# Second-layer attention: score and exp handshake split into 512-column halves, probability residual moved to GpSimd, softmax reciprocal spread over the key tiles

A Trainium2 kernel in raw Bass, reviewed for correctness before it was run.

## The reference

~~~python
import math
import jax, jax.numpy as jnp
from jax import lax
import numpy as np
D_MODEL = 1024
BATCH = 1
SEQ = 1024
DEPTH = 2
GRID_W = 64
CTX_LEN = 256
EPS = 1e-6
Q_BLOCK = 128
ROPE_THETA = 10000.0
F32 = jnp.float32
POOL_WINDOWS = (2, 4, 8, 16)
POOL_GROUP = D_MODEL // 8
POOL_WIDTH = POOL_GROUP * len(POOL_WINDOWS)
DIFF_HEADS = 4
DIFF_HEAD_DIM = 64
DIFF_V_DIM = 2 * DIFF_HEAD_DIM
DIFF_QK_WIDTH = DIFF_HEADS * 2 * DIFF_HEAD_DIM
DIFF_WIDTH = DIFF_HEADS * DIFF_V_DIM
AB_IN_WIDTH = POOL_WIDTH + 2 * DIFF_QK_WIDTH + DIFF_WIDTH
AB_OUT_WIDTH = POOL_WIDTH + DIFF_WIDTH
MLA_HEADS = 16
MLA_NOPE = 64
MLA_ROPE = 32
MLA_QK = MLA_NOPE + MLA_ROPE
MLA_V = 64
MLA_Q_RANK = 384
MLA_KV_RANK = 256
FFN_HIDDEN = -(-(8 * D_MODEL) // (3 * 256)) * 256
N_AB = (DEPTH + 1) // 2
N_MLA = DEPTH // 2
kernel_name = "hybrid_pool_diffattn_mla_prefix_dit"
def rmsnorm(x, g):
    xf = x.astype(F32)
    y = xf * lax.rsqrt(jnp.mean(xf * xf, axis=-1, keepdims=True) + EPS)
    return (y * g.astype(F32)).astype(x.dtype)
def adaln(cond, w, b):
    m = jax.nn.silu(cond) @ w + b
    return jnp.split(m, 6, axis=-1)
def modulate(h, shift, scale):
    return h * (1.0 + scale) + shift
def axial_rope(rows, rot_dim):
    n_freq = rot_dim // 4
    freqs = ROPE_THETA ** (-jnp.arange(n_freq, dtype=F32) / n_freq)
    row = jnp.repeat(jnp.arange(rows, dtype=F32), GRID_W)
    col = jnp.tile(jnp.arange(GRID_W, dtype=F32), rows)
    ang = jnp.concatenate([row[:, None] * freqs, col[:, None] * freqs], axis=-1)
    return jnp.cos(ang), jnp.sin(ang)
def apply_rope(x, cos, sin):
    shp = (cos.shape[0],) + (1,) * (x.ndim - 3) + (cos.shape[1],)
    cs, sn = cos.reshape(shp), sin.reshape(shp)
    xf = x.astype(F32)
    half = x.shape[-1] // 2
    x1, x2 = xf[..., :half], xf[..., half:]
    return jnp.concatenate([x1 * cs - x2 * sn, x1 * sn + x2 * cs], axis=-1).astype(x.dtype)
def sweep_query_blocks(core, q, *kv):
    b, n = q.shape[:2]
    nb = n // Q_BLOCK
    qb = jnp.moveaxis(q.reshape((b, nb, Q_BLOCK) + q.shape[2:]), 1, 0)
    o = lax.map(lambda qi: core(qi, *kv), qb)
    return jnp.moveaxis(o, 0, 1).reshape((b, n) + o.shape[3:])
def attn_core(q, k, v, scale):
    s = jnp.einsum('bqhd,bkhd->bhqk', q.astype(F32), k.astype(F32)) * scale
    p = jax.nn.softmax(s, axis=-1)
    return jnp.einsum('bhqk,bkhe->bqhe', p, v.astype(F32)).astype(v.dtype)
def diff_attn_core(q, k, v, lam, scale):
    s = jnp.einsum('bqhjd,bkhjd->bhjqk', q.astype(F32), k.astype(F32)) * scale
    p = jax.nn.softmax(s, axis=-1)
    pd = p[:, :, 0] - lam * p[:, :, 1]
    return jnp.einsum('bhqk,bkhe->bqhe', pd, v.astype(F32)).astype(v.dtype)
def multiscale_pool(u, pool_w, pool_scale):
    b, n, _ = u.shape
    uf = u.astype(F32)
    cs = jnp.concatenate([jnp.zeros((b, 1, POOL_WIDTH), F32), jnp.cumsum(uf, axis=1)], axis=1)
    t = jnp.arange(n)
    outs = []
    for g, w in enumerate(POOL_WINDOWS):
        lo = jnp.clip(t - w // 2, 0, n)
        hi = jnp.clip(t - w // 2 + w, 0, n)
        sl = slice(g * POOL_GROUP, (g + 1) * POOL_GROUP)
        csg = cs[:, :, sl]
        mean = (csg[:, hi] - csg[:, lo]) / (hi - lo).astype(F32)[None, :, None]
        outs.append(mean - uf[:, :, sl])
    d = jnp.stack(outs, axis=2)
    y = jnp.einsum('blgc,gce->blge', d, pool_w.astype(F32)).reshape(b, n, POOL_WIDTH)
    return (y * pool_scale.astype(F32)).astype(u.dtype)
def pool_diff_mixer(a_lat, a_ctx, w_in, w_out, pool_w, pool_scale, q_g, k_g,
                    lq1, lk1, lq2, lk2, subln_g, lam_init, cos, sin, need_ctx):
    def project(a):
        b, n, _ = a.shape
        p = a @ w_in
        u, q, k, v = jnp.split(p, [POOL_WIDTH, POOL_WIDTH + DIFF_QK_WIDTH,
                                   POOL_WIDTH + 2 * DIFF_QK_WIDTH], axis=-1)
        q = rmsnorm(q.reshape(b, n, DIFF_HEADS, 2, DIFF_HEAD_DIM), q_g)
        k = rmsnorm(k.reshape(b, n, DIFF_HEADS, 2, DIFF_HEAD_DIM), k_g)
        v = v.reshape(b, n, DIFF_HEADS, DIFF_V_DIM)
        return u, q, k, v
    lam = (jnp.exp(jnp.sum(lq1.astype(F32) * lk1.astype(F32)))
           - jnp.exp(jnp.sum(lq2.astype(F32) * lk2.astype(F32))) + lam_init)
    scale = DIFF_HEAD_DIM ** -0.5
    def finish(u, o):
        b, n, _ = u.shape
        o = rmsnorm(o, subln_g) * (1.0 - lam_init)
        mixed = jnp.concatenate([multiscale_pool(u, pool_w, pool_scale),
                                 o.reshape(b, n, DIFF_WIDTH).astype(u.dtype)], axis=-1)
        return mixed @ w_out
    u_l, q_l, k_l, v_l = project(a_lat)
    u_c, q_c, k_c, v_c = project(a_ctx)
    q_l = apply_rope(q_l, cos, sin)
    k_l = apply_rope(k_l, cos, sin)
    k_all = jnp.concatenate([k_c, k_l], axis=1)
    v_all = jnp.concatenate([v_c, v_l], axis=1)
    o_l = sweep_query_blocks(lambda qi, kk, vv: diff_attn_core(qi, kk, vv, lam, scale), q_l, k_all, v_all)
    out_l = finish(u_l, o_l)
    out_c = None
    if need_ctx:
        out_c = finish(u_c, diff_attn_core(q_c, k_c, v_c, lam, scale))
    return out_l, out_c
def mla_mixer(a_lat, a_ctx, w_dq, q_lat_g, w_uq, w_dkv, kv_lat_g, w_ukv,
              q_g, k_g, w_out, cos, sin, need_ctx):
    def keys_values(a):
        b, n, _ = a.shape
        ckv = a @ w_dkv
        c_kv = rmsnorm(ckv[..., :MLA_KV_RANK], kv_lat_g)
        k_rope = ckv[..., MLA_KV_RANK:]
        kvh = (c_kv @ w_ukv).reshape(b, n, MLA_HEADS, MLA_NOPE + MLA_V)
        k = jnp.concatenate([kvh[..., :MLA_NOPE],
                             jnp.broadcast_to(k_rope[:, :, None, :], (b, n, MLA_HEADS, MLA_ROPE))], axis=-1)
        return rmsnorm(k, k_g), kvh[..., MLA_NOPE:]
    def queries(a):
        b, n, _ = a.shape
        q = (rmsnorm(a @ w_dq, q_lat_g) @ w_uq).reshape(b, n, MLA_HEADS, MLA_QK)
        return rmsnorm(q, q_g)
    def rope_tail(t):
        return jnp.concatenate([t[..., :MLA_NOPE], apply_rope(t[..., MLA_NOPE:], cos, sin)], axis=-1)
    scale = MLA_QK ** -0.5
    k_l, v_l = keys_values(a_lat)
    k_c, v_c = keys_values(a_ctx)
    q_l = rope_tail(queries(a_lat))
    k_l = rope_tail(k_l)
    k_all = jnp.concatenate([k_c, k_l], axis=1)
    v_all = jnp.concatenate([v_c, v_l], axis=1)
    b, n, _ = a_lat.shape
    o_l = sweep_query_blocks(lambda qi, kk, vv: attn_core(qi, kk, vv, scale), q_l, k_all, v_all)
    out_l = o_l.reshape(b, n, MLA_HEADS * MLA_V) @ w_out
    out_c = None
    if need_ctx:
        o_c = attn_core(queries(a_ctx), k_c, v_c, scale)
        out_c = o_c.reshape(a_ctx.shape[0], a_ctx.shape[1], MLA_HEADS * MLA_V) @ w_out
    return out_l, out_c
def swiglu(a, wg, wu, wd):
    return (jax.nn.silu(a @ wg) * (a @ wu)) @ wd
def setup_inputs(seed: int = 0) -> dict:
    key = jax.random.key(seed)
    ks = iter(jax.random.split(key, 48))
    def nrm(shape, scale):
        return jax.random.normal(next(ks), shape, F32) * scale
    def gain(shape):
        return 1.0 + 0.1 * jax.random.normal(next(ks), shape, F32)
    D = D_MODEL
    return {
        "x": nrm((BATCH, SEQ, D), 1.0),
        "c": nrm((BATCH, D), 1.0),
        "ctx": nrm((BATCH, CTX_LEN, D), 1.0),
        "c_ctx": nrm((D,), 1.0),
        "mod_w": nrm((DEPTH, D, 6 * D), 0.5 * D ** -0.5),
        "mod_b": nrm((DEPTH, 6 * D), 0.02),
        "norm_mix_g": gain((DEPTH, D)),
        "norm_ffn_g": gain((DEPTH, D)),
        "ffn_w_gate": nrm((DEPTH, D, FFN_HIDDEN), D ** -0.5),
        "ffn_w_up": nrm((DEPTH, D, FFN_HIDDEN), D ** -0.5),
        "ffn_w_down": nrm((DEPTH, FFN_HIDDEN, D), FFN_HIDDEN ** -0.5),
        "ab_w_in": nrm((N_AB, D, AB_IN_WIDTH), D ** -0.5),
        "ab_w_out": nrm((N_AB, AB_OUT_WIDTH, D), AB_OUT_WIDTH ** -0.5),
        "pool_w": nrm((N_AB, len(POOL_WINDOWS), POOL_GROUP, POOL_GROUP), POOL_GROUP ** -0.5),
        "pool_scale": gain((N_AB, POOL_WIDTH)),
        "diff_q_norm_g": gain((N_AB, DIFF_HEAD_DIM)),
        "diff_k_norm_g": gain((N_AB, DIFF_HEAD_DIM)),
        "diff_lam_q1": nrm((N_AB, DIFF_HEAD_DIM), 0.1),
        "diff_lam_k1": nrm((N_AB, DIFF_HEAD_DIM), 0.1),
        "diff_lam_q2": nrm((N_AB, DIFF_HEAD_DIM), 0.1),
        "diff_lam_k2": nrm((N_AB, DIFF_HEAD_DIM), 0.1),
        "diff_subln_g": gain((N_AB, DIFF_V_DIM)),
        "mla_w_dq": nrm((N_MLA, D, MLA_Q_RANK), D ** -0.5),
        "mla_q_lat_g": gain((N_MLA, MLA_Q_RANK)),
        "mla_w_uq": nrm((N_MLA, MLA_Q_RANK, MLA_HEADS * MLA_QK), MLA_Q_RANK ** -0.5),
        "mla_w_dkv": nrm((N_MLA, D, MLA_KV_RANK + MLA_ROPE), D ** -0.5),
        "mla_kv_lat_g": gain((N_MLA, MLA_KV_RANK)),
        "mla_w_ukv": nrm((N_MLA, MLA_KV_RANK, MLA_HEADS * (MLA_NOPE + MLA_V)), MLA_KV_RANK ** -0.5),
        "mla_q_norm_g": gain((N_MLA, MLA_QK)),
        "mla_k_norm_g": gain((N_MLA, MLA_QK)),
        "mla_w_out": nrm((N_MLA, MLA_HEADS * MLA_V, D), (MLA_HEADS * MLA_V) ** -0.5),
    }
def reference(x, c, ctx, c_ctx, mod_w, mod_b, norm_mix_g, norm_ffn_g,
              ffn_w_gate, ffn_w_up, ffn_w_down,
              ab_w_in, ab_w_out, pool_w, pool_scale, diff_q_norm_g, diff_k_norm_g,
              diff_lam_q1, diff_lam_k1, diff_lam_q2, diff_lam_k2, diff_subln_g,
              mla_w_dq, mla_q_lat_g, mla_w_uq, mla_w_dkv, mla_kv_lat_g, mla_w_ukv,
              mla_q_norm_g, mla_k_norm_g, mla_w_out):
    n_lat = x.shape[1]
    rows = n_lat // GRID_W
    cos_d, sin_d = axial_rope(rows, DIFF_HEAD_DIM)
    cos_m, sin_m = axial_rope(rows, MLA_ROPE)
    h, hc = x, ctx
    for layer in range(DEPTH):
        last = layer == DEPTH - 1
        sh1, sc1, g1, sh2, sc2, g2 = adaln(c, mod_w[layer], mod_b[layer])
        csh1, csc1, cg1, csh2, csc2, cg2 = adaln(c_ctx, mod_w[layer], mod_b[layer])
        a_lat = modulate(rmsnorm(h, norm_mix_g[layer]), sh1[:, None], sc1[:, None])
        a_ctx = modulate(rmsnorm(hc, norm_mix_g[layer]), csh1, csc1)
        if layer % 2 == 0:
            i = layer // 2
            lam_init = 0.8 - 0.6 * math.exp(-0.3 * layer)
            m_lat, m_ctx = pool_diff_mixer(
                a_lat, a_ctx, ab_w_in[i], ab_w_out[i], pool_w[i], pool_scale[i],
                diff_q_norm_g[i], diff_k_norm_g[i], diff_lam_q1[i], diff_lam_k1[i],
                diff_lam_q2[i], diff_lam_k2[i], diff_subln_g[i], lam_init,
                cos_d, sin_d, not last)
        else:
            i = layer // 2
            m_lat, m_ctx = mla_mixer(
                a_lat, a_ctx, mla_w_dq[i], mla_q_lat_g[i], mla_w_uq[i], mla_w_dkv[i],
                mla_kv_lat_g[i], mla_w_ukv[i], mla_q_norm_g[i], mla_k_norm_g[i],
                mla_w_out[i], cos_m, sin_m, not last)
        h = h + g1[:, None] * m_lat
        f_lat = modulate(rmsnorm(h, norm_ffn_g[layer]), sh2[:, None], sc2[:, None])
        h = h + g2[:, None] * swiglu(f_lat, ffn_w_gate[layer], ffn_w_up[layer], ffn_w_down[layer])
        if not last:
            hc = hc + cg1 * m_ctx
            f_ctx = modulate(rmsnorm(hc, norm_ffn_g[layer]), csh2, csc2)
            hc = hc + cg2 * swiglu(f_ctx, ffn_w_gate[layer], ffn_w_up[layer], ffn_w_down[layer])
    return h
_drawn_inputs = setup_inputs
def setup_inputs(seed=0):
    import zlib
    import numpy as np
    out = dict(_drawn_inputs(seed))
    spreads = {}
    factors = {'ctx': 3.127,
     'pool_scale': 2.993,
     'diff_q_norm_g': 8.0,
     'diff_k_norm_g': 8.0,
     'diff_lam_q1': 8.0,
     'diff_lam_k1': 8.0,
     'diff_lam_q2': 8.0,
     'diff_lam_k2': 8.0,
     'diff_subln_g': 3.046,
     'mla_w_dq': 2.669,
     'mla_q_lat_g': 8.0,
     'mla_kv_lat_g': 7.003,
     'mla_q_norm_g': 8.0,
     'mla_k_norm_g': 8.0}
    for name, (base, spread) in spreads.items():
        noise = np.random.default_rng([zlib.crc32(name.encode()), seed]).standard_normal(out[name].shape)
        drawn = base * np.exp(spread * noise) if base else spread * noise
        out[name] = __import__('jax').numpy.asarray(drawn.astype(out[name].dtype))
    for name, factor in factors.items():
        out[name] = (out[name] * factor).astype(out[name].dtype)
    return out
~~~

## The kernel before

This version passed the check below.

Parts that the change does not touch are left out, as marked.

~~~python
from contextlib import ExitStack
import numpy as np
import concourse.bass as bass
from concourse import mybir
F32 = mybir.dt.float32
F32R = mybir.dt.float32r
ALU = mybir.AluOpType
ACT = mybir.ActivationFunctionType
AX = mybir.AxisListType
D = 1024
KT = D // 128
LAT, CTX = 1024, 256
T = LAT + CTX
DEPTH = 2
EPS = 1e-6
GRID_W = 64
HEADS0, HD0 = 4, 64
VD0 = 2 * HD0
HEADS1, NOPE, ROPE, VD1 = 16, 64, 32, 64
QK1 = NOPE + ROPE
Q_RANK, KV_RANK = 384, 256
HIDDEN = 2816
HT = HIDDEN // 128
WINDOWS = (2, 4, 8, 16)
PAD = 16
LAM_INIT = 0.8 - 0.6
BANK = 512
CHUNKS = ((0, 512), (512, 512), (1024, 256))
RANGES = ((0, LAT, 0), (LAT, T, 1))
TT = T // 128
QT = LAT // 128
VEC = {}
# ... lines 33 to 40 left out
NVEC = _vec_columns()
# ... lines 42 to 55 left out
RING = 3
class Env:
# ... lines 58 to 60 left out
    def sbuf(self, ctx):
        return lambda name, shape, dt: ctx.enter_context(self.nc.sbuf_tensor(name, shape, dt))
    def phase(self, ctx):
        for h in self.clearing:
            self.nc.release_semaphore(h)
        self.clearing, self.live = self.live, []
        def sem(name):
            self.live.append(self.nc.alloc_semaphore(name=name))
# ... lines 69 to 110 left out
def modulation(e, mod_w):
    nc = e.nc
    with ExitStack() as ctx:
# ... lines 114 to 124 left out
        with nc.Block() as block:
# ... lines 126 to 141 left out
            def _(act):
# ... lines 143 to 146 left out
                act.wait_ge(lam_s, 1)
                nc.scalar.activation(lexp[:], e.ps[:, 7 * BANK:7 * BANK + 2], ACT.Exp).then_inc(lam_e, 1)
                with each(act, iters) as i:
                    for j in range(3):
# ... lines 151 to 184 left out
            def _(dve):
# ... lines 186 to 191 left out
                dve.wait_ge(lam_e, 1)
                nc.vector.tensor_tensor(ldif[:], lexp[:, 1:2], lexp[:, 0:1], ALU.subtract).then_inc(lam_d, 1)
                dve.wait_ge(lam_d, 1)
                nc.vector.tensor_scalar(e.neg_lam[:], ldif[:], -LAM_INIT, None, ALU.add).then_inc(gains, 1)
                a, b = VEC["subln_g"]
                nc.vector.tensor_scalar(e.subln[:], e.vec[:, a:b], 1.0 - LAM_INIT, None, ALU.mult).then_inc(gains, 1)
                a, b = VEC["q_g0"]
                nc.vector.tensor_scalar(e.qg0[:], e.vec[:, a:b], HD0 ** -0.5, None, ALU.mult).then_inc(gains, 1)
                a, b = VEC["q_g1"]
                nc.vector.tensor_scalar(e.qg1[:], e.vec[:, a:b], QK1 ** -0.5, None, ALU.mult).then_inc(gains, 1)
                a, _b = VEC["mod_b"]
                with each(dve, iters) as i:
# ... lines 204 to 218 left out
def norm(e, name, src, groups, width, gain, shift, hi, lo, ranges, load=None):
# ... lines 220 to 222 left out
    G = len(groups)
    order = [(g, k) for g, ks in enumerate(groups) for k in ks]
    nt = len(order)
    with ExitStack() as ctx:
# ... lines 227 to 233 left out
        with nc.Block() as block:
# ... lines 235 to 279 left out
            def _(dve):
# ... lines 281 to 293 left out
                dve.wait_ge(s["rms"], 1)
                nc.vector.reciprocal(rstd[:], rms[:]).then_inc(s["rstd"], 1)
                def scaled(n):
                    g, k = order[n]
# ... lines 298 to 319 left out
def project0(e, stream, ahi, alo):
    nc = e.nc
    S = e.scratch
    p = Piece(stream, [0, 1, 2, 3], HEADS0)
    with ExitStack() as ctx:
# ... lines 325 to 341 left out
        ST, TR = 6 * BANK, 7 * BANK
        with nc.Block() as block:
# ... lines 344 to 355 left out
            def _(pool):
                def rotate(i, j):
                    pool.wait_ge(s["out"], i * 12 + 3 * j + 3 + 3)
                    pool.wait_ge(s["lo"], i * 2 + j + 1)
                    nc.gpsimd.tensor_tensor(rot[:, j, 0:LAT], xg[:, j, 0:LAT], cos[:], ALU.mult).then_inc(s["mul"], 1)
                    nc.gpsimd.tensor_scalar(rot[:, j, LAT:T], xg[:, j, LAT:T], 1.0, None, ALU.mult).then_inc(s["mul"], 1)
                    pool.wait_ge(s[f"xs{j}"], i * 64 + 64)
                    nc.gpsimd.tensor_tensor(xs[:, j, :], xs[:, j, :], sin[:], ALU.mult).then_inc(s["mul"], 1)
                    pool.wait_ge(s["mul"], i * 6 + 3 * j + 3)
                    nc.gpsimd.tensor_tensor(rot[:, j, 0:LAT], rot[:, j, 0:LAT], xs[:, j, :], ALU.add).then_inc(s["rot"], 1)
                pool.wait_ge(s["tab"], 32)
                with each(pool, HEADS0) as i:
# ... lines 368 to 373 left out
            def _(act):
# ... lines 375 to 399 left out
                def high(i, j):
                    act.wait_ge(s["nrm"], i * 2 + j + 2)
                    act.wait_ge(s["st"], i * 128 + 64 * j + 1)
                    nc.scalar.activation(qh[:, 0, :], rot[:, j, :], ACT.Copy).then_inc(s["hi"], 1)
                def store(i, j):
                    act.wait_ge(s["lo"], i * 2 + j + 3)
                    dst = S["q0"] if j == 0 else S["k0"]
                    for m in range(2):
                        for x, buf in enumerate((qh, ql)):
                            act.dma_start(dst[bass.ds(i * 4 + (2 * m + x), 1), :, :].rearrange("o p t -> p (o t)"),
                                          buf[64 * m:64 * m + 64, 0, :].bitcast(F32)).then_inc(s["st"], 16)
                with each(act, HEADS0) as i:
                    evict_qk(i, 0)
# ... lines 413 to 432 left out
                    store(i, 1)
                act.wait_ge(s["st"], HEADS0 * 128 + 1)
                act.wait_ge(s["stv"], HEADS0 * 16 + 1)
                act.wait_ge(s["stu"], HEADS0 * 16 + 1)
# ... lines 437 to 478 left out
            def _(dve):
                def recip(i, j):
                    dve.wait_ge(s["rms"], i * 2 + j + 2)
                    nc.vector.reciprocal(rstd[:], rms[:]).then_inc(s["rec"], 1)
                    dve.wait_ge(s["rec"], i * 2 + j + 1)
                    dve.wait_ge(s["bc"], i * 2 + j + 1)
                    nc.vector.tensor_copy(wide[:].rearrange("p (m d) -> p m d", d=HD0),
# ... lines 486 to 492 left out
                def low(i, j):
                    dve.wait_ge(s["hi"], i * 2 + j + 1)
                    nc.vector.tensor_tensor(ql[:, 0, :], rot[:, j, :], qh[:, 0, :].bitcast(F32),
                                            ALU.subtract).then_inc(s["lo"], 1)
                with each(dve, HEADS0) as i:
                    recip(i, 0)
# ... lines 499 to 501 left out
                    for c, (a, w) in enumerate(CHUNKS):
                        dve.wait_ge(s["vhi"], i * 3 + c + 1)
                        nc.vector.tensor_tensor(vs[:, 4 * c:4 * c + w // 128, 1, :],
                                                e.ps[:, TR:TR + w].rearrange("p (t v) -> p t v", v=128),
                                                vs[:, 4 * c:4 * c + w // 128, 0, :].bitcast(F32),
                                                ALU.subtract).then_inc(s["vlo"], 1)
                    normed(i, 1)
                    low(i, 1)
# ... lines 510 to 519 left out
def attention0(e, ot):
    nc, S = e.nc, e.scratch
    NQ, NK = 10, 22
    with ExitStack() as ctx:
# ... lines 524 to 537 left out
        TB, OB = 6 * BANK, 7 * BANK
# ... lines 539 to 546 left out
        with nc.Block() as block:
            @block.sync
            def _(sp):
                e.clear_old(sp)
                free_at_start(sp, [(s["exp"], 2), (s["comb"], 2), (s["turn"], 1), (s["pv"], 2), (s["lo"], 1), (s["out"], 1)])
                for h in range(HEADS0):
# ... lines 553 to 562 left out
                    if h >= 2:
                        sp.wait_ge(s["pv"], NK * (h - 1) + 2)
                    sp.dma_start(vs[:, par, :, :, :].rearrange("p t x v -> p (t x v)").bitcast(F32),
                                 S["v0"][h, :, :]).then_inc(s[f"v{par}"], 16)
            def walk(step):
                for h in range(HEADS0):
# ... lines 569 to 573 left out
            def _(pe):
                def score(h, q, m, c):
                    a, w = CHUNKS[c]
                    def run():
                        par, at = h % 2, 2 * (NQ * h + q) + m
                        if q == 0 and m == 0 and c == 0:
                            pe.wait_ge(s[f"qk{par}"], 160 * (h // 2 + 1))
                        pe.wait_ge(s["exp"], at + 1)
                        o = e.ps[:, m * 3 * BANK + a:m * 3 * BANK + a + w]
                        st = qs[:, par, m, q * 128:(q + 1) * 128]
# ... lines 584 to 599 left out
                def value(k):
                    def run():
# ... lines 602 to 614 left out
                        nc.tensor.matmul(o, vh, pl, start=False, stop=False)
                        nc.tensor.matmul(o, vl, ph, start=False, stop=final).then_inc(s["pv"], 1)
                    return run
                done = [0]
# ... lines 619 to 630 left out
            def _(dve):
                def step(h, q, keys):
                    for k in keys:
# ... lines 634 to 636 left out
                        nc.vector.tensor_tensor(ptl[:, k % 2, 0:n], e.ps[:, TB:TB + n], pth[:, k % 2, 0:n].bitcast(F32),
                                                ALU.subtract).then_inc(s["lo"], 1)
                    if q is None:
                        return
                    at = NQ * h + q
                    a, b = span(q)
                    for m in range(2):
                        dve.wait_ge(s["scores"], 2 * at + m + 1)
                        nc.vector.tensor_reduce(nb[:, (2 * at + m) % 4:(2 * at + m) % 4 + 1],
                                                e.ps[:, m * 3 * BANK + a:m * 3 * BANK + b], AX.X, ALU.max,
                                                negate=True).then_inc(s["max"], 1)
                    dve.wait_ge(s["exp"], 2 * at + 2 + 2)
                    dve.wait_ge(s["comb"], at + 1)
                    x = 2 * (at % 2)
                    nc.vector.reciprocal(rr[:, x:x + 2], rs[:, x:x + 2]).then_inc(s["rec"], 1)
                walk(step)
            @block.scalar
            def _(act):
                def step(h, q, keys):
                    for k in keys:
                        u, kk, qts = unit(k)
                        n = 128 * len(qts)
                        act.wait_ge(s["turn"], k + 2)
                        act.wait_ge(s["pv"], k + 1)
                        nc.scalar.activation(pth[:, k % 2, 0:n], e.ps[:, TB:TB + n], ACT.Copy).then_inc(s["hi"], 1)
                        if kk == 0 and k:
# ... lines 663 to 669 left out
                    for m in range(2):
# ... lines 671 to 675 left out
                        nc.scalar.activation(dst, e.ps[:, m * 3 * BANK + a:m * 3 * BANK + b], ACT.Exp,
                                             bias=nb[:, x:x + 1], accum_out=rs[:, x:x + 1]).then_inc(s["exp"], 1)
                    act.wait_ge(s["rec"], at + 1)
                    x = 2 * (at % 2)
                    nc.scalar.activation(probs(q, a, b), probs(q, a, b), ACT.Copy, scale=rr[:, x:x + 1]).then_inc(s["scaled"], 1)
                def copy_out(k):
                    u, kk, qts = unit(k)
                    n, h = 128 * len(qts), k // NK
                    act.wait_ge(s["pv"], k + 1 + 2)
                    nc.scalar.activation(ot[:, h, qts[0] * 128:qts[0] * 128 + n], e.ps[:, OB:OB + n],
                                         ACT.Copy).then_inc(s["out"], 1)
# ... lines 687 to 690 left out
            def _(pool):
                for h in range(HEADS0):
                    for q in range(NQ):
                        at = NQ * h + q
                        a, b = span(q)
                        x = 2 * (at % 2)
                        pool.wait_ge(s["rec"], at + 1)
                        nc.gpsimd.tensor_scalar(p1[:, at % 2, a:b], p1[:, at % 2, a:b], rr[:, x + 1:x + 2],
                                                e.neg_lam[:, 0:1], ALU.mult, ALU.mult).then_inc(s["mul"], 1)
# ... lines 700 to 703 left out
def pool_mixer(e, ahi, alo):
    nc, S = e.nc, e.scratch
    segs = ((PAD, 0, LAT), (3 * PAD + LAT, LAT, CTX))
    W = LAT + CTX + 4 * PAD
    G = len(WINDOWS)
    with ExitStack() as ctx:
# ... lines 710 to 716 left out
        with nc.Block() as block:
# ... lines 718 to 727 left out
            def _(pool):
                nc.gpsimd.memset(u[:], 0.0).then_inc(s["zero"], 1)
            def low(dve, g):
                for c, (a, w) in enumerate(CHUNKS):
                    dve.wait_ge(s["hi"], 3 * g + c + 1)
                    x = VEC["pool_scale"][0] + g
                    nc.vector.scalar_tensor_tensor(alo[:, g, a:a + w], e.ps[:, (g % 2) * 3 * BANK + a:(g % 2) * 3 * BANK + a + w],
                                                   e.vec[:, x:x + 1], ahi[:, g, a:a + w].bitcast(F32),
                                                   ALU.mult, ALU.subtract).then_inc(s["lo"], 1)
            @block.vector
            def _(dve):
                dve.wait_ge(s["in"], 16 * (2 + 2 * G))
                sums = 0
                for g, w in enumerate(WINDOWS):
# ... lines 742 to 762 left out
                    for at, t, n in segs:
                        nc.vector.scalar_tensor_tensor(d[:, g % 2, t:t + n], src[:, at:at + n], 1.0 / w, u[:, g, at:at + n],
                                                       ALU.mult, ALU.subtract).then_inc(s["d"], 1)
                    if g:
                        low(dve, g - 1)
# ... lines 768 to 779 left out
            def _(act):
                for g in range(G):
                    x = VEC["pool_scale"][0] + g
                    for c, (a, w) in enumerate(CHUNKS):
                        act.wait_ge(s["y"], 3 * g + c + 1)
                        nc.scalar.activation(ahi[:, g, a:a + w], e.ps[:, (g % 2) * 3 * BANK + a:(g % 2) * 3 * BANK + a + w],
                                             ACT.Copy, scale=e.vec[:, x:x + 1]).then_inc(s["hi"], 1)
def mix_out(e, name, stream, h, acts, n_tok, w_dram, layer, load_h=None):
    nc = e.nc
    chunks = [c for c in CHUNKS if c[0] < n_tok]
# ... lines 790 to 837 left out
def ffn(e, name, stream, h, ahi, alo, n_tok, w_dram, layer):
# ... lines 839 to 845 left out
    with ExitStack() as ctx:
# ... lines 847 to 853 left out
        NB = KT * n
        with nc.Block() as block:
# ... lines 856 to 934 left out
            def _(dve):
                def tile(p, i, ju, at, t):
# ... lines 937 to 943 left out
                    for c, (a, w) in enumerate(chunks):
                        dve.wait_ge(s["hi"], at * n + c + 1)
                        nc.vector.tensor_tensor(hl[:, t, a:a + w], hm[:, a:a + w], hh[:, t, a:a + w].bitcast(F32),
                                                ALU.subtract).then_inc(s["lo"], 1)
                def add(pair):
                    dve.wait_ge(s["out"], pair * NB + 2)
# ... lines 950 to 965 left out
def latents1(e, stream, ahi, alo, cq, ck, kx, ksq, cos, sin):
    nc = e.nc
    p = Piece(stream, [0, 1, 2, 0, 1, 2], 1)
    R = slice(NOPE, QK1)
    with ExitStack() as ctx:
# ... lines 971 to 975 left out
        with nc.Block() as block:
# ... lines 977 to 987 left out
            def _(pool):
# ... lines 989 to 991 left out
                pool.wait_ge(s["xs"], 32)
                nc.gpsimd.tensor_tensor(kx[R, 0:LAT], kx[R, 0:LAT], cos[R, :], ALU.mult).then_inc(s["mul"], 1)
                nc.gpsimd.tensor_tensor(xs[R, :], xs[R, :], sin[R, :], ALU.mult).then_inc(s["mul"], 1)
                pool.wait_ge(s["mul"], 2)
                nc.gpsimd.tensor_tensor(kx[R, 0:LAT], kx[R, 0:LAT], xs[R, :], ALU.add).then_inc(s["mul"], 1)
                pool.wait_ge(s["mul"], 3)
            @block.tensor
# ... lines 999 to 1029 left out
def heads1(e, stream, cqh, cql, ckh, ckl, kx, ksq, cos, sin):
    nc, S = e.nc, e.scratch
    p = Piece(stream, [0, 1, 2, 3], HEADS1 // 2)
    KQ, KK = Q_RANK // 128, KV_RANK // 128
    R = slice(NOPE, QK1)
    QT = LAT // 128
    with ExitStack() as ctx:
# ... lines 1037 to 1049 left out
        ST, TR, RB = 6 * BANK, 7 * BANK, 3 * BANK
        VCH = ((0, 8), (8, 2))
        with nc.Block() as block:
# ... lines 1053 to 1063 left out
            def _(pool):
                def rotate(i, x):
                    h = i * 2 + x
                    pool.wait_ge(e.split_done, p.number(i, 2 * x + 1) + 1 + RING)
                    pool.wait_ge(s["xs"], h * 32 + 32)
                    nc.gpsimd.tensor_tensor(xg[R, :], xg[R, :], cos[R, :], ALU.mult).then_inc(s["mul"], 1)
                    pool.wait_ge(s["mul"], h * 2 + 1)
                    nc.gpsimd.tensor_tensor(xs[R, :], xs[R, :], sin[R, :], ALU.mult).then_inc(s["mul"], 1)
                    pool.wait_ge(s["mul"], h * 2 + 2)
                    nc.gpsimd.tensor_tensor(xg[R, :], xg[R, :], xs[R, :], ALU.add).then_inc(s["rot"], 1)
                    pool.wait_ge(s["rot"], h + 2)
                with each(pool, p.iters) as i:
# ... lines 1076 to 1130 left out
            def _(act):
# ... lines 1132 to 1188 left out
                def store(h, j):
                    act.wait_ge(s["lo"], h * 2 + j + 3)
                    st, dst, bufs = ((s["stq"], S["q1"], (qh, ql)), (s["stk"], S["k1"], (kh, kl)))[j]
                    for x, buf in enumerate(bufs):
                        act.dma_start(dst[bass.ds(h * 2 + x, 1), :, :].rearrange("o p t -> p (o t)"),
                                      buf[0:QK1, :].bitcast(F32)).then_inc(st, 16)
                act.wait_ge(s["ones"], TT)
                with each(act, p.iters) as i:
                    head(i, 0)
                    head(i, 1)
                act.wait_ge(s["stq"], HEADS1 * 32 + 1)
                act.wait_ge(s["stk"], HEADS1 * 32 + 1)
                act.wait_ge(s["stv"], HEADS1 * 16 + 1)
            @block.vector
            def _(dve):
                def recip(h, j):
                    tt = (QT, TT)[j]
                    dve.wait_ge(s["rms"], h * 2 + j + 2)
                    dve.wait_ge(s["bc"], h * 2 + j + 1)
                    nc.vector.reciprocal(rstd[:, 0:tt], rms[:, 0:tt]).then_inc(s["rstd"], 1)
                def normed(h, j):
                    dve.wait_ge(s["bc"], h * 2 + j + 2)
# ... lines 1211 to 1215 left out
                def low(h, j):
                    dve.wait_ge(s["hi"], h * 2 + j + 1)
                    dst, src, hi = ((ql, xg, qh), (kl, kn, kh))[j]
                    nc.vector.tensor_tensor(dst[0:QK1, :], src[0:QK1, :], hi[0:QK1, :].bitcast(F32),
                                            ALU.subtract).then_inc(s["lo"], 1)
                def vlow(h, c):
                    t0, n = VCH[c]
                    dve.wait_ge(s["vhi"], h * 2 + c + 1)
                    nc.vector.tensor_tensor(vs[:, t0:t0 + n, 2, :], e.ps[:, TR:TR + n * 64].rearrange("p (t v) -> p t v", v=64),
                                            vs[:, t0:t0 + n, 0, :].bitcast(F32), ALU.subtract).then_inc(s["vlo"], 1)
                for t in range(TT):
                    nc.vector.tensor_copy(vs[:, t, 1, :], e.sel[:, 2:2 + VD1]).then_inc(s["ones"], 1)
                with each(dve, p.iters) as i:
                    for x in range(2):
                        h = i * 2 + x
                        recip(h, 0)
                        vlow(h, 0)
                        normed(h, 0)
                        recip(h, 1)
                        low(h, 0)
                        vlow(h, 1)
                        normed(h, 1)
                        low(h, 1)
def attention1(e, oh, ol):
    nc, S = e.nc, e.scratch
    with ExitStack() as ctx:
        sb, sem = e.phase(ctx)
        qs = sb("a1_q", [128, 2, 2, LAT], F32R)
        ks = sb("a1_k", [128, 2, 2, T], F32R)
        vs = sb("a1_v", [128, 2, TT, 3 * VD1], F32R)
        p = sb("a1_p", [128, 2, LAT], F32)
        ph, pl = sb("a1_ph", [128, 2, LAT], F32R), sb("a1_pl", [128, 2, LAT], F32R)
        raw, rec, whole = sb("a1_raw", [128, LAT], F32), sb("a1_recip", [64, LAT], F32), sb("a1_whole", [128, LAT], F32)
        top, neg = sb("a1_top", [128, QT, 3], F32), sb("a1_negmax", [128, QT], F32R)
        ident = sb("a1_ident", [128, 128], F32R)
        s = {x: sem("a1_" + x) for x in ("qk0", "qk1", "v0", "v1", "rows", "aux", "auxr", "neg", "st", "exp", "pla", "plb",
                                         "pv", "raw", "rec", "whole", "ohi", "out")}
        OB, XB = 4 * BANK, 6 * BANK
        KS, MAXES = TT, 20
        AUX = MAXES + 2
        UNITS = {1: range(0, 3), 2: range(3, 6), 3: range(6, 9), 4: range(9, 12), 5: range(12, 15), 6: range(15, 18),
                 7: range(18, 20), 8: range(20, 22)}
        def unit(u):
            return (u // 2, u % 2) if u < 16 else (2 * (u - 16), 2)
        def walk(eng, step):
            def head(h, par, tiles, more=True):
                for kk in range(KS):
                    step(h, par, tiles, kk, more)
            head(0, 0, (0, None))
            with each(eng, HEADS1 // 2 - 1) as i:
                head(i * 2 + 1, 1, (i, i))
                head(i * 2 + 2, 0, (i + 1, i))
            head(HEADS1 - 1, 1, (HEADS1 // 2 - 1,) * 2, False)
        with nc.Block() as block:
            @block.sync
            def _(sp):
                e.clear_old(sp)
                free_at_start(sp, [(s["auxr"], 2), (s["exp"], 4), (s["pv"], 2), (s["raw"], 1), (s["rec"], 1),
                                   (s["whole"], 1), (s["ohi"], 1), (s["out"], 1), (s["neg"], 1)])
                def load(h, par, first):
                    if not first:
                        sp.wait_ge(s["st"], h * KS - KS)
                    for x in range(2):
                        sp.dma_start(qs[0:QK1, par, x, :].bitcast(F32), S["q1"][bass.ds(h * 2 + x, 1), :, :]
                                     .rearrange("o p t -> p (o t)")).then_inc(s[f"qk{par}"], 16)
                        sp.dma_start(ks[0:QK1, par, x, :].bitcast(F32), S["k1"][bass.ds(h * 2 + x, 1), :, :]
                                     .rearrange("o p t -> p (o t)")).then_inc(s[f"qk{par}"], 16)
                    if not first:
                        sp.wait_ge(s["pv"], h * KS - KS + 2)
                    sp.dma_start(vs[:, par, :, :].rearrange("p t v -> p (t v)").bitcast(F32),
                                 S["v1"][bass.ds(h, 1), :, :].rearrange("o p f -> p (o f)")).then_inc(s[f"v{par}"], 16)
                load(0, 0, True)
                load(1, 1, True)
                with each(sp, HEADS1 // 2 - 1) as i:
                    load(i * 2 + 2, 0, False)
                    load(i * 2 + 3, 1, False)
            @block.tensor
            def _(pe):
                def aux(g, par, u):
                    bank = XB + (u % 2) * BANK
                    if u == 0:
                        pe.wait_ge(s[f"qk{par}"], (g - par) * 32 + 64)
                    if u == MAXES:
                        pe.wait_ge(s["neg"], g + 2)
                    pe.wait_ge(s["auxr"], g * AUX + u + 1)
                    if u >= MAXES:
                        for x in range(4):
                            q = (u - MAXES) * 4 + x
                            last = nc.tensor.matmul(e.ps[:, bank + x * 128:bank + (x + 1) * 128],
                                                    neg[:, q:q + 1].broadcast_to([128, 128]), ident[:], start=True, stop=True)
                    elif u < 16:
                        q, c = unit(u)
                        last = nc.tensor.matmul(e.ps[:, bank:bank + BANK], qs[0:QK1, par, 0, q * 128:(q + 1) * 128],
                                                ks[0:QK1, par, 0, c * BANK:(c + 1) * BANK], start=True, stop=True)
                    else:
                        for x in range(2):
                            q = unit(u)[0] + x
                            last = nc.tensor.matmul(e.ps[:, bank + x * CTX:bank + (x + 1) * CTX],
                                                    qs[0:QK1, par, 0, q * 128:(q + 1) * 128],
                                                    ks[0:QK1, par, 0, LAT:T], start=True, stop=True)
                    last.then_inc(s["aux"], 1)
                def scores(h, par, kk):
                    k = h * KS + kk
                    if kk == 0:
                        pe.wait_ge(s["auxr"], h * AUX + AUX + 2)
                    pe.wait_ge(s["exp"], k * 2 + 2)
                    kh_, kl_ = (ks[0:QK1 + 1, par, x, kk * 128:(kk + 1) * 128] for x in range(2))
                    for a in (0, BANK):
                        o = (kk % 2) * 2 * BANK + a
                        qh_, ql_ = (qs[0:QK1 + 1, par, x, a:a + BANK] for x in range(2))
                        last = products(nc, e.ps[:, o:o + BANK], [(kh_, kl_, qh_, ql_)])
                    last.then_inc(s["st"], 1)
                def value(h, par, kk):
                    k = h * KS + kk
                    if kk == 0:
                        pe.wait_ge(s[f"v{par}"], (h - par) * 8 + 16)
                        pe.wait_ge(s["raw"], h + 1)
                    pe.wait_ge(s["pla"], k + 1)
                    pe.wait_ge(s["plb"], k + 1)
                    vone, vl = vs[:, par, kk, 0:2 * VD1], vs[:, par, kk, 2 * VD1:3 * VD1]
                    for a in (0, BANK):
                        h_, l_ = ph[:, kk % 2, a:a + BANK], pl[:, kk % 2, a:a + BANK]
                        o = OB + a
                        nc.tensor.matmul(e.ps[:, o:o + BANK], vone, h_, start=kk == 0, stop=False)
                        nc.tensor.matmul(e.ps[0:VD1, o:o + BANK], vl, h_, start=False, stop=False)
                        last = nc.tensor.matmul(e.ps[:, o:o + BANK], vone, l_, start=False, stop=kk == KS - 1)
                    last.then_inc(s["pv"], 1)
                def step(h, par, tiles, kk, more):
                    if kk < KS - 1:
                        scores(h, par, kk + 1)
                    elif more:
                        scores(h + 1, 1 - par, 0)
                    if more:
                        for u in UNITS.get(kk, ()):
                            aux(h + 1, 1 - par, u)
                    value(h, par, kk)
                pe.wait_ge(s["rows"], 8)
                for u in range(AUX):
                    aux(0, 0, u)
                scores(0, 0, 0)
                walk(pe, step)
            def place(buf, par, tile):
                return buf[64 * par:64 * par + 64, bass.ds(tile, 1), 0:LAT].rearrange("p o t -> p (o t)")
            def lower(k, kk, half):
                c = slice(half * BANK, half * BANK + BANK)
                return pl[:, kk % 2, c], p[:, kk % 2, c], ph[:, kk % 2, c].bitcast(F32), ALU.subtract
            @block.vector
            def _(dve):
                def read_aux(g, par, u):
                    bank = XB + (u % 2) * BANK
                    dve.wait_ge(s["aux"], g * AUX + u + 1)
                    if u >= MAXES:
                        x = u - MAXES
                        nc.vector.tensor_copy(qs[QK1:QK1 + 1, par, 0, x * BANK:(x + 1) * BANK],
                                              e.ps[QK1:QK1 + 1, bank:bank + BANK]).then_inc(s["auxr"], 1)
                        return
                    q, c = unit(u)
                    if u < 16:
                        nc.vector.tensor_reduce(top[:, q:q + 1, c], e.ps[:, bank:bank + BANK], AX.X, ALU.max).then_inc(s["auxr"], 1)
                    else:
                        nc.vector.tensor_reduce(top[:, q:q + 2, c], e.ps[:, bank:bank + BANK].rearrange("p (q k) -> p q k", k=CTX),
                                                AX.X, ALU.max).then_inc(s["auxr"], 1)
                    if u == MAXES - 1:
                        dve.wait_ge(s["auxr"], g * AUX + MAXES + 2)
                        nc.vector.tensor_reduce(neg[:, :], top[:, :, :], AX.X, ALU.max, negate=True).then_inc(s["neg"], 1)
                def step(h, par, tiles, kk, more):
                    k = h * KS + kk
                    dve.wait_ge(s["exp"], k * 2 + 2 + 4)
                    nc.vector.tensor_tensor(*lower(k, kk, 0)).then_inc(s["pla"], 1)
                    if more:
                        for u in UNITS.get(kk, ()):
                            if u == 0:
                                dve.wait_ge(s["neg"], h + 2)
                            read_aux(h + 1, 1 - par, u)
                    if kk == 0 and tiles[1] is not None:
                        divide(h - 1, 1 - par)
                    if kk == 1 and tiles[1] is not None:
                        low(h - 1, 1 - par, tiles[1])
                def divide(g, par):
                    dve.wait_ge(s["raw"], g + 2)
                    dve.wait_ge(s["whole"], g + 1)
                    nc.vector.reciprocal(rec[:, :], raw[64:128, :]).then_inc(s["rec"], 1)
                    dve.wait_ge(s["rec"], g + 2)
                    dve.wait_ge(s["out"], g + 1)
                    nc.vector.tensor_tensor(whole[64 * par:64 * par + 64, :], raw[0:64, :], rec[:, :],
                                            ALU.mult).then_inc(s["whole"], 1)
                def low(g, par, tile):
                    dve.wait_ge(s["ohi"], g + 2)
                    nc.vector.tensor_tensor(place(ol, par, tile), whole[64 * par:64 * par + 64, :],
                                            place(oh, par, tile).bitcast(F32), ALU.subtract).then_inc(s["out"], 1)
                zeros = p[:].rearrange("p x t -> p (x t)")[QK1:QK1 + 1, :]
                nc.vector.memset(zeros, 0.0).then_inc(s["rows"], 1)
                nc.vector.tensor_copy(ident[:], e.ident[:]).then_inc(s["rows"], 1)
                dve.wait_ge(s["rows"], 2)
                for par in range(2):
                    nc.vector.tensor_scalar(ks[QK1:QK1 + 1, par, 0, :], zeros[:, 0:T], 1.0, None, ALU.add).then_inc(s["rows"], 1)
                    nc.vector.tensor_copy(ks[QK1:QK1 + 1, par, 1, :], zeros[:, 0:T]).then_inc(s["rows"], 1)
                    nc.vector.tensor_copy(qs[QK1:QK1 + 1, par, 1, :], zeros[:, 0:LAT]).then_inc(s["rows"], 1)
                for u in range(AUX):
                    read_aux(0, 0, u)
                walk(dve, step)
                divide(HEADS1 - 1, 1)
                low(HEADS1 - 1, 1, HEADS1 // 2 - 1)
                dve.wait_ge(s["out"], HEADS1 + 1)
            @block.scalar
            def _(act):
                def step(h, par, tiles, kk, more):
                    k = h * KS + kk
                    act.wait_ge(s["st"], k + 1)
                    act.wait_ge(s["pv"], k + 1)
                    b = e.ps[:, (kk % 2) * 2 * BANK:(kk % 2) * 2 * BANK + LAT]
                    nc.scalar.activation(ph[:, kk % 2, :], b, ACT.Exp).then_inc(s["exp"], 1)
                    nc.scalar.activation(p[:, kk % 2, :], b, ACT.Exp).then_inc(s["exp"], 1)
                    if kk == 0 and tiles[1] is not None:
                        copy_out(h - 1)
                    if kk == 1 and tiles[1] is not None:
                        high(h - 1, 1 - par, tiles[1])
                def copy_out(g):
                    act.wait_ge(s["pv"], g * KS + KS + 2)
                    act.wait_ge(s["whole"], g + 1)
                    nc.scalar.activation(raw[:, :], e.ps[:, OB:OB + LAT], ACT.Copy).then_inc(s["raw"], 1)
                def high(g, par, tile):
                    act.wait_ge(s["whole"], g + 2)
                    nc.scalar.activation(place(oh, par, tile), whole[64 * par:64 * par + 64, :], ACT.Copy).then_inc(s["ohi"], 1)
                walk(act, step)
                copy_out(HEADS1 - 1)
                high(HEADS1 - 1, 1, HEADS1 // 2 - 1)
            @block.gpsimd
            def _(pool):
                def step(h, par, tiles, kk, more):
                    k = h * KS + kk
                    pool.wait_ge(s["exp"], k * 2 + 2 + 4)
                    nc.gpsimd.tensor_tensor(*lower(k, kk, 1)).then_inc(s["plb"], 1)
                walk(pool, step)
def program(nc, dram, out):
    e = Env(nc, dram)
    stream = Stream()
    top = ExitStack()
    with top:
        sb = e.sbuf(top)
        def sem(name):
            return top.enter_context(nc.semaphore(name))
        e.scratch = {n: nc.dram_tensor("scratch_" + n, shape, dt, kind="Internal").ap() for n, shape, dt in (
            ("q0", (HEADS0 * 4, HD0, T), F32), ("k0", (HEADS0 * 4, HD0, T), F32),
            ("v0", (HEADS0, 128, TT * 2 * VD0), F32), ("u0", (HEADS0, 128, T), F32),
            ("q1", (HEADS1 * 2, QK1, LAT), F32), ("k1", (HEADS1 * 2, QK1, T), F32),
            ("v1", (HEADS1, 128, TT * 3 * VD1), F32))}
        e.ps = top.enter_context(nc.psum_tensor("ps", [128, 8 * BANK], F32))
        e.vec, e.ident, e.sel = sb("vec", [128, NVEC], F32), sb("ident", [128, 128], F32), sb("sel", [128, 130], F32)
        e.eps, e.neg_lam, e.subln = sb("eps", [128, 1], F32), sb("neg_lam", [128, 1], F32), sb("subln", [128, 1], F32)
        e.qg0, e.qg1 = sb("qg0", [128, 1], F32), sb("qg1", [128, 1], F32)
        e.spare = sb("spare", [128, 1], F32)
        e.mod = sb("mod", [128, DEPTH * 48, 2], F32)
        e.gain = sb("gain", [128, 4, KT, 2], F32)
# ... lines 1470 to 1482 left out
        with nc.Block() as block:
# ... lines 1484 to 1487 left out
            def _(pe):
                pe.sem_inc(e.w_used, RING)
        def acts(c, name, n_tok=T, tiles=KT):
            return (e.sbuf(c)(name + "_hi", [128, tiles, n_tok], F32R), e.sbuf(c)(name + "_lo", [128, tiles, n_tok], F32R))
        def adaln(name, h, hi, lo, which, layer, part, n_tok=T, load=None):
            ranges = RANGES if n_tok == T else RANGES[:1]
            norm(e, name, lambda k: h[:, k, 0:n_tok], [list(range(KT))], D,
# ... lines 1495 to 1572 left out
def _lay_out(i):
    A = {k: np.asarray(v) for k, v in i.items()}
# ... lines 1575 to 1593 left out
    d["w_down1"] = np.concatenate([_columns(A["mla_w_dq"][0]), _columns(kv[:, :KV_RANK]),
                                   _columns(np.tile(kv[:, KV_RANK:], (1, 4)))])
# ... lines 1596 to 1608 left out
    for name, key in (("q_g0", "diff_q_norm_g"), ("k_g0", "diff_k_norm_g")):
        put(name, np.tile(A[key][0], 2)[:, None])
# ... lines 1611 to 1623 left out
def kernel(**inputs):
# ... lines 1625 to 1628 left out
    dram = {k: nc.dram_tensor("in_" + k, v.shape, mybir.dt.from_np(v.dtype), kind="ExternalInput").ap()
            for k, v in arrays.items()}
    out = nc.dram_tensor("out_0", (KT, 128, LAT), F32, kind="ExternalOutput").ap()
# ... lines 1632 to 1635 left out
~~~

## The change

The change refines the pipeline of `attention1`. Scores, exponentials and value products now hand over per 512-column half, so ScalarE can start on one PSUM bank while TensorE fills the next. GpSimd computes the whole low part of the probabilities. VectorE is left with the max and aux work, with `divide` and `low`, and with a reciprocal cut into eight 128-column pieces, one per key tile, so that one long instruction no longer blocks the aux reads.

~~~diff
--- before.py
+++ after.py
@@ -1247,9 +1247,9 @@
         ph, pl = sb("a1_ph", [128, 2, LAT], F32R), sb("a1_pl", [128, 2, LAT], F32R)
         raw, rec, whole = sb("a1_raw", [128, LAT], F32), sb("a1_recip", [64, LAT], F32), sb("a1_whole", [128, LAT], F32)
         top, neg = sb("a1_top", [128, QT, 3], F32), sb("a1_negmax", [128, QT], F32R)
         ident = sb("a1_ident", [128, 128], F32R)
-        s = {x: sem("a1_" + x) for x in ("qk0", "qk1", "v0", "v1", "rows", "aux", "auxr", "neg", "st", "exp", "pla", "plb",
+        s = {x: sem("a1_" + x) for x in ("qk0", "qk1", "v0", "v1", "rows", "aux", "auxr", "neg", "st", "exp", "pl",
                                          "pv", "raw", "rec", "whole", "ohi", "out")}
         OB, XB = 4 * BANK, 6 * BANK
         KS, MAXES = TT, 20
         AUX = MAXES + 2
@@ -1269,13 +1269,13 @@
         with nc.Block() as block:
             @block.sync
             def _(sp):
                 e.clear_old(sp)
-                free_at_start(sp, [(s["auxr"], 2), (s["exp"], 4), (s["pv"], 2), (s["raw"], 1), (s["rec"], 1),
+                free_at_start(sp, [(s["auxr"], 2), (s["exp"], 8), (s["pv"], 2), (s["raw"], 1),
                                    (s["whole"], 1), (s["ohi"], 1), (s["out"], 1), (s["neg"], 1)])
                 def load(h, par, first):
                     if not first:
-                        sp.wait_ge(s["st"], h * KS - KS)
+                        sp.wait_ge(s["st"], h * 2 * KS - 2 * KS)
                     for x in range(2):
                         sp.dma_start(qs[0:QK1, par, x, :].bitcast(F32), S["q1"][bass.ds(h * 2 + x, 1), :, :]
                                      .rearrange("o p t -> p (o t)")).then_inc(s[f"qk{par}"], 16)
                         sp.dma_start(ks[0:QK1, par, x, :].bitcast(F32), S["k1"][bass.ds(h * 2 + x, 1), :, :]
@@ -1317,24 +1317,22 @@
                 def scores(h, par, kk):
                     k = h * KS + kk
                     if kk == 0:
                         pe.wait_ge(s["auxr"], h * AUX + AUX + 2)
-                    pe.wait_ge(s["exp"], k * 2 + 2)
                     kh_, kl_ = (ks[0:QK1 + 1, par, x, kk * 128:(kk + 1) * 128] for x in range(2))
-                    for a in (0, BANK):
+                    for x, a in enumerate((0, BANK)):
+                        pe.wait_ge(s["exp"], k * 4 + 2 * x + 2)
                         o = (kk % 2) * 2 * BANK + a
                         qh_, ql_ = (qs[0:QK1 + 1, par, x, a:a + BANK] for x in range(2))
-                        last = products(nc, e.ps[:, o:o + BANK], [(kh_, kl_, qh_, ql_)])
-                    last.then_inc(s["st"], 1)
+                        products(nc, e.ps[:, o:o + BANK], [(kh_, kl_, qh_, ql_)]).then_inc(s["st"], 1)
                 def value(h, par, kk):
                     k = h * KS + kk
                     if kk == 0:
                         pe.wait_ge(s[f"v{par}"], (h - par) * 8 + 16)
                         pe.wait_ge(s["raw"], h + 1)
-                    pe.wait_ge(s["pla"], k + 1)
-                    pe.wait_ge(s["plb"], k + 1)
                     vone, vl = vs[:, par, kk, 0:2 * VD1], vs[:, par, kk, 2 * VD1:3 * VD1]
-                    for a in (0, BANK):
+                    for x, a in enumerate((0, BANK)):
+                        pe.wait_ge(s["pl"], k * 2 + x + 1)
                         h_, l_ = ph[:, kk % 2, a:a + BANK], pl[:, kk % 2, a:a + BANK]
                         o = OB + a
                         nc.tensor.matmul(e.ps[:, o:o + BANK], vone, h_, start=kk == 0, stop=False)
                         nc.tensor.matmul(e.ps[0:VD1, o:o + BANK], vl, h_, start=False, stop=False)
@@ -1355,11 +1353,8 @@
                 scores(0, 0, 0)
                 walk(pe, step)
             def place(buf, par, tile):
                 return buf[64 * par:64 * par + 64, bass.ds(tile, 1), 0:LAT].rearrange("p o t -> p (o t)")
-            def lower(k, kk, half):
-                c = slice(half * BANK, half * BANK + BANK)
-                return pl[:, kk % 2, c], p[:, kk % 2, c], ph[:, kk % 2, c].bitcast(F32), ALU.subtract
             @block.vector
             def _(dve):
                 def read_aux(g, par, u):
                     bank = XB + (u % 2) * BANK
@@ -1378,25 +1373,26 @@
                     if u == MAXES - 1:
                         dve.wait_ge(s["auxr"], g * AUX + MAXES + 2)
                         nc.vector.tensor_reduce(neg[:, :], top[:, :, :], AX.X, ALU.max, negate=True).then_inc(s["neg"], 1)
                 def step(h, par, tiles, kk, more):
-                    k = h * KS + kk
-                    dve.wait_ge(s["exp"], k * 2 + 2 + 4)
-                    nc.vector.tensor_tensor(*lower(k, kk, 0)).then_inc(s["pla"], 1)
+                    if tiles[1] is not None and kk < QT:
+                        recip(h - 1, kk)
+                    if tiles[1] is not None and kk == QT:
+                        divide(h - 1, 1 - par)
                     if more:
                         for u in UNITS.get(kk, ()):
                             if u == 0:
                                 dve.wait_ge(s["neg"], h + 2)
                             read_aux(h + 1, 1 - par, u)
-                    if kk == 0 and tiles[1] is not None:
-                        divide(h - 1, 1 - par)
-                    if kk == 1 and tiles[1] is not None:
+                    if kk == QT + 1 and tiles[1] is not None:
                         low(h - 1, 1 - par, tiles[1])
+                def recip(g, x):
+                    if x == 0:
+                        dve.wait_ge(s["raw"], g + 2)
+                        dve.wait_ge(s["whole"], g + 1)
+                    nc.vector.reciprocal(rec[:, x * 128:(x + 1) * 128], raw[64:128, x * 128:(x + 1) * 128]).then_inc(s["rec"], 1)
                 def divide(g, par):
-                    dve.wait_ge(s["raw"], g + 2)
-                    dve.wait_ge(s["whole"], g + 1)
-                    nc.vector.reciprocal(rec[:, :], raw[64:128, :]).then_inc(s["rec"], 1)
-                    dve.wait_ge(s["rec"], g + 2)
+                    dve.wait_ge(s["rec"], g * QT + QT)
                     dve.wait_ge(s["out"], g + 1)
                     nc.vector.tensor_tensor(whole[64 * par:64 * par + 64, :], raw[0:64, :], rec[:, :],
                                             ALU.mult).then_inc(s["whole"], 1)
                 def low(g, par, tile):
@@ -1413,23 +1409,28 @@
                     nc.vector.tensor_copy(qs[QK1:QK1 + 1, par, 1, :], zeros[:, 0:LAT]).then_inc(s["rows"], 1)
                 for u in range(AUX):
                     read_aux(0, 0, u)
                 walk(dve, step)
+                for x in range(QT):
+                    recip(HEADS1 - 1, x)
                 divide(HEADS1 - 1, 1)
                 low(HEADS1 - 1, 1, HEADS1 // 2 - 1)
                 dve.wait_ge(s["out"], HEADS1 + 1)
             @block.scalar
             def _(act):
                 def step(h, par, tiles, kk, more):
                     k = h * KS + kk
-                    act.wait_ge(s["st"], k + 1)
-                    act.wait_ge(s["pv"], k + 1)
-                    b = e.ps[:, (kk % 2) * 2 * BANK:(kk % 2) * 2 * BANK + LAT]
-                    nc.scalar.activation(ph[:, kk % 2, :], b, ACT.Exp).then_inc(s["exp"], 1)
-                    nc.scalar.activation(p[:, kk % 2, :], b, ACT.Exp).then_inc(s["exp"], 1)
+                    for x in range(2):
+                        act.wait_ge(s["st"], k * 2 + x + 1)
+                        if x == 0:
+                            act.wait_ge(s["pv"], k + 1)
+                        c = slice(x * BANK, (x + 1) * BANK)
+                        b = e.ps[:, (kk % 2) * 2 * BANK + x * BANK:(kk % 2) * 2 * BANK + (x + 1) * BANK]
+                        nc.scalar.activation(ph[:, kk % 2, c], b, ACT.Exp).then_inc(s["exp"], 1)
+                        nc.scalar.activation(p[:, kk % 2, c], b, ACT.Exp).then_inc(s["exp"], 1)
                     if kk == 0 and tiles[1] is not None:
                         copy_out(h - 1)
-                    if kk == 1 and tiles[1] is not None:
+                    if kk == QT and tiles[1] is not None:
                         high(h - 1, 1 - par, tiles[1])
                 def copy_out(g):
                     act.wait_ge(s["pv"], g * KS + KS + 2)
                     act.wait_ge(s["whole"], g + 1)
@@ -1443,10 +1444,13 @@
             @block.gpsimd
             def _(pool):
                 def step(h, par, tiles, kk, more):
                     k = h * KS + kk
-                    pool.wait_ge(s["exp"], k * 2 + 2 + 4)
-                    nc.gpsimd.tensor_tensor(*lower(k, kk, 1)).then_inc(s["plb"], 1)
+                    for x in range(2):
+                        pool.wait_ge(s["exp"], k * 4 + 2 * x + 2 + 8)
+                        c = slice(x * BANK, (x + 1) * BANK)
+                        nc.gpsimd.tensor_tensor(pl[:, kk % 2, c], p[:, kk % 2, c], ph[:, kk % 2, c].bitcast(F32),
+                                                ALU.subtract).then_inc(s["pl"], 1)
                 walk(pool, step)
 def program(nc, dram, out):
     e = Env(nc, dram)
     stream = Stream()
~~~

## The check

The check is the build for the chip, then a run in the instruction-level simulator with its race detector on. The run must end, and the outputs must be finite and agree with the reference within bounds. The ways it can end:

A. it passes
B. a data race: two accesses to the same memory (SBUF, PSUM or DRAM) that nothing orders, a PSUM bank conflict among them
C. a semaphore race: a wait that different increments can meet, or an increment or clear that is not ordered with a wait and can change what the wait sees
D. deadlock or hang: instructions wait on each other for ever, whether the build finds the cycle, the simulator stops, or the run times out
E. NaN or inf turns up in an output or on the way
F. wrong values: finite, but they differ from the reference by more than the check allows
G. a read of memory that was never written or still holds another tile's data, or an access out of bounds
H. the build refuses the kernel: no space, an operand or instruction that the hardware rules do not allow, or a check of the builder such as low-precision accumulation
I. the chip stops the program with an error

## The review, before the run

Below, k = 10h + kk runs from 0 to 159. KS = 10 is even, so kk % 2 equals k % 2 across heads.

**Score banks and `exp`.**
- `exp` starts at 8 and ACT adds 4 per step, in the order ph0, p0, ph1, p1.
- PE waits `k * 4 + 2 * x + 2`. For k = 0 and 1 that is 2, 4, 6 and 8, all met by the free credit.
- For k = 2 it is 10 and 12, meaning both reads of that half at step 0 are done. This is exact for every k.
- Each half has its own 2 KiB bank, so ACT reads half 0 while PE writes half 1 without sharing a bank.

**`st`.**
- PE adds one per half through `products(...).then_inc(s["st"], 1)`. ACT waits `k * 2 + x + 1`, and the last value is 320.
- SP's reload wait was rescaled to `h * 2 * KS - 2 * KS`. For h = 2 that is 20, all of head 0's scores.

**`ph`, `p`, `pl`.**
- ACT waits `pv >= k + 1` at x = 0. With two credits this means value(k-2) is done.
- Pool waits `k * 4 + 2 * x + 2 + 8`, exactly 8 + 4k + 2(x+1), so both exps of that half have landed.
- Pool is now the only writer of `pl` and the only incrementer of its semaphore. PE waits `k * 2 + x + 1` before touching `ph` or `pl` of that half.
- The `pv` increment follows the second half's wait. It therefore covers Pool's reads of `p` and `ph` before ACT overwrites them two steps later.

**VectorE without its `exp` wait.** This is the place that deserves the least trust, since earlier ordering could have leaned on that wait.
- Row 96 of `qs`, written by `read_aux` for head h+1, was last read by scores of head h-1. DVE waits `aux`, which PE raises after those matmuls in its own order.
- `top` is guarded by `neg >= h + 2` at u = 0. `neg` is guarded by the aux waits for units 20 and 21.
- The zeros row in `p` is finished before PE passes `rows >= 8`, so before ACT's first write to `p`.

**Reciprocal pieces.**
- `rec` now starts at 0 and gains 8 per head. `divide` waits `g * QT + QT`, which matches, and the eight slices cover all 1024 columns.
- Piece 0 waits for `raw >= g + 2` and `whole >= g + 1`. The first says copy_out(g) is done, the second that divide(g-1) has finished reading `rec`. Later pieces follow in DVE order.
- copy_out(g) waits `whole >= g + 1`, so divide(g-1) and the pieces before it have finished with `raw`.
- The tail issues all eight pieces for head 15. There `raw` reaches 17 and `whole` reaches 16, as required.

**Deadlock.**
- ACT's `high(h-1)` at kk = 8 needs divide at DVE's kk = 8. DVE must first finish aux units up to 19, which PE issues in step 7.
- PE's step 7 needs score banks freed by ACT's step 6 and value(6). Its own value comes after the aux units. Nothing there needs ACT beyond kk = 8.
- ACT's exps for kk = 8 precede `high`, so Pool and PE's value(8) proceed.
- `low` at kk = 9 needs `ohi` from kk = 8. PE's next-head scores in step 9 need aux reads 20 and 21, which DVE does after divide in kk = 8. No cycle results.
- copy_out(h-1) at kk = 0 needs divide(h-2), which ran in the previous head.

**End of phase.** The last waits consume the full counts: `exp` 648, `st` 320, `pl` 320, `rec` 128, `out` 17. No late increment is left for the next phase's clear.

**Build and numerics.**
- The generator expressions in `scores` have their own `x`, so the enumerated `x` is intact.
- No use of `lower`, `pla` or `plb` remains. No tile grew.
- GpSimd touches SBUF only, in keeping with the Trainium skill's "PSUM — Partial Sum Buffer" page. It already did this same subtract with an F32R output on the other half.
- The arithmetic per element is unchanged. `raw[64:128]` into `rec` and the 0:64 operands of divide keep their old partitions.

The remaining doubt is the larger semaphore totals and the extra register-valued waits in the loops. Phases that already passed wait on values above 500.

A 0.92, B 0.02, C 0.02, D 0.02, E 0.003, F 0.007, G 0.003, H 0.005, I 0.002

Forecast: A

## The result

The version passed the check.

## Why

The change re-counts one handshake in halves, and every waiter on it was re-counted with it. Below, k = 10h + kk runs from 0 to 159.

**Score banks.** ACT now adds four to `exp` per step, and the free credit went from 4 to 8. PE waits `k * 4 + 2 * x + 2`. For k = 2 that is 10 and 12, so both reads of that half at step 0 are done. The last Pool wait is 4·159 + 2 + 2 + 8 = 648, and the count ends at 8 + 640 = 648. Had the credit stayed 4, the count would end at 644. Pool's last step comes after ACT's last exp in the data flow, and it would wait for 646 on an engine with no exp left to issue: a hang (not run).

**Reload of `qs` and `ks`.** The scores now raise `st` twice per tile, and SP's wait became `h * 2 * KS - 2 * KS`. For h = 2 that is 20, all of head 0. With the old `h * KS - KS` it would be 10, five tiles of head 0, and the DMA could overwrite operands that later scores still read (not run).

**Probabilities.** Pool waits for both exps of a half and is the only engine that raises `pl`; PE waits `k * 2 + x + 1` in the same order of halves. Two engines adding to this one semaphore would let either half satisfy the wait (not run). The earlier version kept `pla` and `plb` apart for its two producers. The `pv` increment follows both halves, so ACT's `pv >= k + 1` covers PE's reads of `ph` and `pl` and Pool's reads of `p` and `ph` two steps back.

**VectorE without its `exp` wait.** That wait used to pace DVE. What remains is enough. `read_aux` waits `aux`, which PE raises after the scores that last read row 96 of that `qs` buffer. `top` is held by `neg >= h + 2`. `neg` is rewritten only after DVE has waited for the earlier head's aux units 20 and 21, whose matmuls read it.

**Reciprocal pieces.** `rec` left the `free_at_start` list and gains eight per head, so `g * QT + QT` means all eight pieces of head g. With one free credit left in place, the wait would pass after seven, and for heads 14 and 15 `divide` would read columns 896 to 1023 with no wait on the piece that writes them (not run). The Trainium skill's "VectorE: DVE Perf Modes" page states that the pipeline drain does not make a read after a write on this engine safe. Across heads, piece 0 waits `whole >= g + 1`, and `copy_out(g)` waits the same value, so `divide(g - 1)` has finished with `rec` and `raw`.

**Moved calls.** ACT issues `high` at kk = 8 after its exps of that step. The `divide` it waits for needs DVE's aux units up to 19, which PE issues in step 7 ahead of that step's value product, and up to there PE needs nothing from ACT beyond step 6. No cycle closes.

One passing run of each version is the whole evidence; no version with a wait left out is shown. `products`, `each`, `free_at_start` and `clear_old` are among the lines left out, and their part rests on both versions passing. The result does not give the size of the numeric margin, nor whether the kernel became faster.

## On a chip

The pass settles order and values under the simulator, not speed or on-chip float32r arithmetic, for which nothing is shown. The Trainium skill's "GPSIMD Engine Reference" page measures a two-input fp32 elementwise op at about twice VectorE's time, so whether moving the whole subtract to GpSimd pays is open until it is timed on a chip.

## The review in hindsight

The forecast was right. The deciding step was to follow the new unit of counting through every waiter: PE's 10 and 12 at k = 2, SP's 20 at h = 2, and the totals of 648, 320 and 128 at the end. Those sums show that on these semaphores no credit is missing and none is left over.

It also picked a sensible place to distrust. VectorE lost a wait that could have protected other buffers by accident, and the review named a separate guard for row 96 of `qs`, for `top`, for `neg` and for the zeros row.

One guard went unstated: `whole` is overwritten by `divide`, and the wait `dve.wait_ge(s["out"], g + 1)` keeps it behind `low(g - 1)`, which itself waited for ACT's `high`. That line is unchanged, but `divide`, `high` and `low` all moved to later key tiles, so it deserved a sentence.

## What to carry to other kernels

When a handshake is cut into finer pieces, recompute every wait on that semaphore, the free credits given at the start and the waits on other queues, such as a DMA reload. Then compare the last wait with the final count.

When an engine gives up a task, list the buffers that the removed wait may have protected and name the line that orders each one now. When one long instruction becomes several, a consumer's wait must mean every piece that it reads, with no start credit standing in for a piece.
